# A change to a kernel

A Trainium2 kernel in Tile for eight cores. Each change is traced through the code before it is run; then its result is given, and at the end why.

## The inputs

From the reference program:

~~~python
D_MODEL = 1024
BATCH = 1
SEQ = 1024
DEPTH = 2
GRID_W = 64
CTX_LEN = 256
N_BRANCH = 4
BRANCH_W = 256
EPS = 1e-6
ROPE_BASE = 10000.0
BLOCK = 128
NEG_INF = -1e30
POOL_WINDOWS = (2, 4, 8, 16)
POOL_GROUP = BRANCH_W // len(POOL_WINDOWS)
MLA_HEADS = 4
MLA_NOPE = 64
MLA_ROPE = 32
MLA_V = 64
MLA_Q_RANK = 192
MLA_KV_RANK = 128
DIFF_HEADS = 4
DIFF_QK = 32
DIFF_V = 2 * DIFF_QK
SWA_HEADS = 4
SWA_KV_HEADS = 2
SWA_HEAD = 64
SWA_WINDOW = 128
SPLITS = (
    ('pool_in', BRANCH_W),
    ('mla_cq', MLA_Q_RANK),
    ('mla_ckv', MLA_KV_RANK),
    ('mla_kr', MLA_ROPE),
    ('diff_q', DIFF_HEADS * 2 * DIFF_QK),
    ('diff_k', DIFF_HEADS * 2 * DIFF_QK),
    ('diff_v', DIFF_HEADS * DIFF_V),
    ('swa_q', SWA_HEADS * SWA_HEAD),
    ('swa_k', SWA_KV_HEADS * SWA_HEAD),
    ('swa_v', SWA_KV_HEADS * SWA_HEAD),
    ('gates', N_BRANCH * BRANCH_W),
    ('merge', N_BRANCH * D_MODEL),
)
IN_COLS = sum(w for _, w in SPLITS)
_drawn_inputs = setup_float32
def setup_float32(seed: int = 0) -> dict:
    key = jax.random.key(0)
    ks = jax.random.split(key, 24)
    L = DEPTH
    def nrm(k, shape, s):
        return jax.random.normal(k, shape, jnp.float32) * s
    return {
        'x': nrm(ks[0], (BATCH, SEQ, D_MODEL), 1.0),
        'c': nrm(ks[1], (BATCH, D_MODEL), 1.0),
        'ctx': nrm(ks[2], (BATCH, CTX_LEN, D_MODEL), 1.0),
        'c_ctx': nrm(ks[3], (D_MODEL,), 1.0),
        'w_mod': nrm(ks[4], (L, D_MODEL, 3 * D_MODEL), 0.5 * D_MODEL ** -0.5),
        'b_mod': nrm(ks[5], (L, 3 * D_MODEL), 0.01),
        'g_pre': 1.0 + nrm(ks[6], (L, D_MODEL), 0.05),
        'g_post': 1.0 + nrm(ks[7], (L, D_MODEL), 0.05),
        'w_in': nrm(ks[8], (L, D_MODEL, IN_COLS), D_MODEL ** -0.5),
        'w_pool': nrm(ks[9], (L, len(POOL_WINDOWS), POOL_GROUP, POOL_GROUP), POOL_GROUP ** -0.5),
        's_pool': 1.0 + nrm(ks[10], (L, BRANCH_W), 0.05),
        'g_cq': 1.0 + nrm(ks[11], (L, MLA_Q_RANK), 0.05),
        'w_uq': nrm(ks[12], (L, MLA_Q_RANK, MLA_HEADS * (MLA_NOPE + MLA_ROPE)), MLA_Q_RANK ** -0.5),
        'g_ckv': 1.0 + nrm(ks[13], (L, MLA_KV_RANK), 0.05),
        'w_uk': nrm(ks[14], (L, MLA_KV_RANK, MLA_HEADS * MLA_NOPE), MLA_KV_RANK ** -0.5),
        'w_uv': nrm(ks[15], (L, MLA_KV_RANK, MLA_HEADS * MLA_V), MLA_KV_RANK ** -0.5),
        'lam_q1': nrm(ks[16], (L, DIFF_QK), 0.1),
        'lam_k1': nrm(ks[17], (L, DIFF_QK), 0.1),
        'lam_q2': nrm(ks[18], (L, DIFF_QK), 0.1),
        'lam_k2': nrm(ks[19], (L, DIFF_QK), 0.1),
        'g_diff': 1.0 + nrm(ks[20], (L, DIFF_V), 0.05),
        'sink': nrm(ks[21], (L, SWA_HEADS), 0.5),
        'w_br': nrm(ks[22], (L, N_BRANCH, BRANCH_W, D_MODEL), BRANCH_W ** -0.5),
        'w_out': nrm(ks[23], (L, D_MODEL, D_MODEL), D_MODEL ** -0.5),
    }
def setup_float32(seed=0):
    import zlib
    import numpy as np
    out = dict(_drawn_inputs(seed))
    spreads = {}
    factors = {'b_mod': 3.038,
     'g_post': 2.801,
     's_pool': 3.756,
     'g_cq': 8.0,
     'g_ckv': 8.0,
     'lam_q1': 4.642,
     'lam_q2': 5.247,
     'lam_k2': 5.109,
     'g_diff': 4.497,
     'sink': 64.0}
    for name, (base, spread) in spreads.items():
        noise = np.random.default_rng([zlib.crc32(name.encode()), seed]).standard_normal(out[name].shape)
        drawn = base * np.exp(spread * noise) if base else spread * noise
        out[name] = __import__('jax').numpy.asarray(drawn.astype(out[name].dtype))
    for name, factor in factors.items():
        out[name] = (out[name] * factor).astype(out[name].dtype)
    return out
def setup_inputs():
    return {k: jnp.asarray(v).astype(jnp.bfloat16) for k, v in setup_float32(0).items()}
~~~

## The kernel

This version passes the check below. Parts that the changes do not touch are left out, as marked.

~~~python
import math
import numpy as np
import ml_dtypes
import concourse.bass as bass
from concourse import mybir
A = mybir.ActivationFunctionType
O = mybir.AluOpType
X = mybir.AxisListType.X
BF = mybir.dt.bfloat16
HF = mybir.dt.float16
F32 = mybir.dt.float32
AXES = ("core_a", "core_b", "hbm")
GRP = [list(range(8))]
EPS = 1e-6
NEG = -1e30
def input_shard_spec():
    return {
        "x": (None, AXES, None),
        "ctx": (None, AXES, None),
        "w_mod": (None, None, AXES),
        "b_mod": (None, AXES),
        "w_br": (None, None, None, AXES),
    }
def _rot(dim, total, lo=0):
    m = np.zeros((128, 128), np.float32)
    h = dim // 2
    for base in range(lo, total, dim):
        for i in range(h):
            m[base + i + h, base + i] = -1.0
            m[base + i, base + i + h] = 1.0
    return m
def _rope(tok, dim):
    n = dim // 4
    inv = np.exp(-math.log(10000.0) * np.arange(n, dtype=np.float32) / n).astype(np.float32)
    row = (tok // 64).astype(np.float32)
    col = (tok % 64).astype(np.float32)
    ang = np.concatenate([row[:, None] * inv, col[:, None] * inv], axis=-1)
    return np.cos(ang), np.sin(ang)
def _common():
    bs = np.zeros((128, 128), np.float32)
    for p in range(128):
        for q in range(128):
            bs[p, q] = 1.0 if p % 32 == q % 32 else 0.0
    return np.concatenate([np.eye(128, dtype=np.float32), _rot(32, 128), _rot(64, 128), _rot(32, 96, 64), bs], axis=1)
def _rope_tables():
    out = np.zeros((8, 128, 6, 160), np.float32)
    kr = np.zeros((8, 128, 2, 32), np.float32)
    for c in range(8):
        tok = c * 128 + np.arange(128)
        for ti, (dim, total, lo) in enumerate(((32, 128, 0), (64, 128, 0), (32, 96, 64))):
            cs, sn = _rope(tok, dim)
            cT = np.ones((128, 160), np.float32)
            sT = np.zeros((128, 160), np.float32)
            for p in range(lo, total):
                j = (p - lo) % dim % (dim // 2)
                cT[p, :128] = cs[:, j]
                sT[p, :128] = sn[:, j]
            out[c, :, 2 * ti] = cT
            out[c, :, 2 * ti + 1] = sT
        cs, sn = _rope(tok, 32)
        kr[c, :, 0] = np.concatenate([cs, cs], axis=1)
        kr[c, :, 1] = np.concatenate([-sn, sn], axis=1)
    return out.reshape(8, 128, 960), kr.reshape(8, 128, 64)
def _pool_band(n, w):
    b = np.zeros((n, n), np.float32)
    for t in range(n):
        lo = min(max(t - w // 2, 0), n)
        hi = min(max(t - w // 2 + w, 0), n)
        b[lo:hi, t] = 1.0 / (hi - lo)
        b[t, t] -= 1.0
    return b
POOL_IDX = {(0, 0): 0, (0, 1): 1, (3, 2): 2, (3, 3): 3, (3, 4): 4, (7, 6): 5, (7, 7): 6}
def _pool_mask_tables():
    out = np.zeros((8, 128, 11 * 64 + 128 + 512), np.float32)
    for c in range(8):
        g, par = c // 2, c % 2
        w = (2, 4, 8, 16)[g]
        bl = _pool_band(1024, w)
        bc = _pool_band(256, w)
        tb = np.zeros((128, 11, 64), np.float32)
        for (b, bp), i in POOL_IDX.items():
            o = b * 128 + par * 64
            tb[:, i] = bl[bp * 128:(bp + 1) * 128, o:o + 64]
        for j in range(2):
            cols = np.concatenate([np.arange(16) + r * 32 + par * 16 for r in range(4 * j, 4 * j + 4)])
            for jp in range(2):
                tb[:, 7 + 2 * j + jp] = bc[jp * 128:(jp + 1) * 128][:, cols]
        out[c, :, :704] = tb.reshape(128, 704)
        j = np.arange(128)[:, None]
        t = np.arange(64)[None, :] + par * 64
        left = np.where(j <= t, 0.0, NEG)
        right = np.where(j >= t, 0.0, NEG)
        out[c, :, 704:768] = left
        out[c, :, 768:832] = right
        mq = np.full((128, 4, 128), NEG, np.float32)
        mq[0:64, 0] = right.T
        mq[0:64, 1] = 0.0
        mq[0:64, 2] = left.T
        mq[64:128, 1] = right.T
        mq[64:128, 2] = 0.0
        mq[64:128, 3] = left.T
        out[c, :, 832:] = mq.reshape(128, 512)
    return out
def _bc(ap, axis, n):
    ap = ap.unsqueeze(axis)
    shape = list(ap.shape)
    shape[axis] = n
    return ap.broadcast_to(shape)
def kernel(tc, ins, outs):
    nc = tc.nc
    with (
        nc.allow_low_precision(reason="bf16 operands, fp32 accumulation"),
        tc.sbuf_pool(name="sb", bufs=1) as sb,
        tc.psum_pool(name="ps", bufs=1) as pp,
    ):
        _body(tc, nc, ins, outs[0], sb, pp)
def _body(tc, nc, ins, out, sb, pp):
    PE, V, S, G, Q = nc.tensor, nc.vector, nc.scalar, nc.gpsimd, nc.sync
    pid = nc.partition_id()
    gid = pid // 2
    par = pid % 2
    def T(shape, dt, name, bufs=None, tag=None):
        return sb.tile(shape, dt, name=name, tag=tag or name, bufs=bufs or 1)
    def P1(dt=F32, shape=(128, 512)):
        return pp.tile(list(shape), dt, name="b1", tag="b1", bufs=4)
    def P2():
        return pp.tile([128, 2, 512], F32, name="b2", tag="b2", bufs=2)
    hfa = lambda a: np.ascontiguousarray(a).astype(np.float16)
    bfa = lambda a: np.ascontiguousarray(a).astype(ml_dtypes.bfloat16)
    rope_np, kr_np = _rope_tables()
    d_com = nc.inline_tensor(hfa(_common()[:, 0:512]), name="tcommon")
    d_idb = nc.inline_tensor(bfa(np.eye(128)), name="tidb")
    d_rope = nc.inline_tensor(hfa(rope_np), name="trope")
    d_kr = nc.inline_tensor(np.ascontiguousarray(kr_np), name="tkr")
    pm_np = _pool_mask_tables()
    d_pt = nc.inline_tensor(hfa(pm_np[:, :, 0:704]), name="tpool")
    d_mk = nc.inline_tensor(bfa(pm_np[:, :, 704:1344]), name="tmask")
    d_bs = nc.inline_tensor(np.ascontiguousarray(_common()[:, 512:640]), name="tbs")
    VR = T([48, 128], BF, "VR")
    identB = T([128, 128], BF, "identB")
    Q.dma_start(out=VR[0:8, :], in_=ins["c"][0, :].rearrange("(k p) -> k p", p=128))
    S.dma_start(out=VR[8:16, :], in_=ins["c_ctx"][:].rearrange("(k p) -> k p", p=128))
    Q.dma_start(out=VR[16:22, :], in_=ins["b_mod"][:, :].rearrange("l (k p) -> (l k) p", p=128))
    S.dma_start(out=VR[22:38, :], in_=ins["g_pre"][:, :].rearrange("l (k p) -> (l k) p", p=128))
    Q.dma_start(out=identB[:], in_=d_idb[:, :])
    xb = T([128, 1024], BF, "xb", tag="xn")
    xcb = T([128, 256], BF, "xcb")
    S.dma_start(out=xb[:], in_=ins["x"][0])
    for j in range(4):
        S.dma_start(out=xcb[32 * j:32 * j + 32, :], in_=ins["ctx"][0][:, 256 * j:256 * j + 256])
    def ld(dst, src, dep=None, eng=None):
        if dep is not None:
            idx = (slice(0, 1),) + (0,) * (len(dst.shape) - 2) + (slice(0, 1),)
            (eng or V).tensor_copy(dst[idx], dep)
        Q.dma_start(out=dst, in_=src)
    def rstd(dst, ms):
        G.tensor_scalar(ms, ms, EPS, None, O.add)
        G.tensor_tensor(dst, ms, mhalf[:, 0:dst.shape[1]], O.pow)
    def warm(n, rhs):
        pw = P1()
        for _ in range(n):
            PE.matmul(pw[:] if len(rhs.shape) == 2 else pw[:].rearrange("p (a b) -> p a b", b=rhs.shape[2]), ident, rhs, start=True, stop=True)
    def load_wmod(l, tag, size, dep=None):
        w_ = T([128, size], BF, "wmod%d" % l, tag=tag)[:, 0:3072].rearrange("p (k c) -> p k c", k=8)
        ld(w_, ins["w_mod"][l].rearrange("(k p) c -> p k c", p=128), dep)
        return w_
    wmod0 = load_wmod(0, "hA", 10240)
    com = T([128, 512], HF, "com")
    S.dma_start(out=com[:], in_=d_com[:, :])
    ident = com[:, 0:128]
    pmD, pmS, pmM = com[:, 128:256], com[:, 256:384], com[:, 384:512]
    bsf = T([128, 128], F32, "bsf")
    S.dma_start(out=bsf[:], in_=d_bs[:, :])
    vecT = T([128, 48], F32, "vecT")
    pv = P1(BF, (128, 1024))
    PE.transpose(pv[:, 0:38], VR[0:38, :], identB[0:38, 0:38])
    V.tensor_copy(vecT[:, 0:38], pv[:, 0:38])
    tnh = T([128, 16], F32, "tnh")
    cs = T([128, 2, 8], HF, "cs")
    S.activation(tnh[:], vecT[:, 0:16], A.Tanh, scale=0.5)
    V.scalar_tensor_tensor(cs[:].rearrange("p v k -> p (v k)"), tnh[:], 1.0, vecT[:, 0:16], O.add, O.mult)
    def fence(tile_ap, dep, eng=None):
        (eng or V).tensor_copy(tile_ap, dep)
    mods, scls, gatebs = [None, None], [None, None], [None, None]
    def gather(dst, src, pat):
        with tc.collective(replica_groups=GRP, shared_outs=[dst], sems=1) as cc:
            (r,) = cc.sems
            inc = cc.remote_dma_broadcast_einops(dst, src, remote_sem=r, repeat=pat)
            cc.wait_inc(r, inc, acquire=[dst])
    def a2a(dst, src, pat="R p S f -> S p R f"):
        with tc.collective(replica_groups=GRP, shared_outs=[dst], sems=1) as cc:
            (r,) = cc.sems
            inc = cc.remote_dma_broadcast_einops(dst, src, remote_sem=r, rearrange=pat)
            cc.wait_inc(r, inc, acquire=[dst])
    def modulation(l, wmod):
        pm = P1()
        for b in range(3):
            for k in range(8):
                PE.matmul(pm[:, 2 * b:2 * b + 2], wmod[:, k, 128 * b:128 * b + 128], cs[:, :, k], start=(k == 0), stop=(k == 7))
        modT = T([128, 3, 2], F32, "modT")
        V.scalar_tensor_tensor(modT[:], pm[:, 0:6].rearrange("p (a v) -> p a v", v=2), 0.5, _bc(vecT[:, 16 + 3 * l:19 + 3 * l], 2, 2), O.mult, O.add)
        modA = T([128, 8, 6], F32, "modA%d" % l)
        gather(modA[:], modT[:].rearrange("p a v -> p (a v)"), "R p f -> S p R f")
        md = modA[:].rearrange("p r (b v) -> p (r b) v", v=2)
        scl = T([128, 2, 8], F32, "scl%d" % l)
        gb = T([128, 2, 8], HF, "gateb%d" % l)
# ... lines 207 to 221 left out
    PS = T([128, 8, 256], HF, "PS")
# ... lines 223 to 228 left out
    Q.dma_start(out=rope[:].rearrange("p a b -> p (a b)"), in_=d_rope[bass.ds(pid, 1)].rearrange("a p f -> (a p) f"))
    krt = T([128, 2, 32], F32, "krt")
    Q.dma_start(out=krt[:].rearrange("p a b -> p (a b)"), in_=d_kr[bass.ds(pid, 1)].rearrange("a p f -> (a p) f"))
# ... lines 232 to 247 left out
        S.dma_start(out=VR[42:44, :], in_=ins["g_ckv"][:, :])
        S.dma_start(out=VR[44:46, 64:128], in_=ins["g_diff"][:, :])
        S.dma_start(out=VR[46:48, 64:128], in_=ins["s_pool"][:, bass.ds(gid * 64, 64)])
# ... lines 251 to 274 left out
    XS = {"X1": 4160, "X2": 4160, "X3": 1920}
    def XT(name, tag, dt=HF):
        return T([128, XS[tag]], dt, name, tag=tag)[:]
    def load_wq(l, part, dep=None, mid=None, eng=None):
        W = ins["w_in"][l].rearrange("(k p) c -> p k c", p=128)
# ... lines 280 to 306 left out
    def load_small(l, dep=None):
        W = ins["w_in"][l].rearrange("(k p) c -> p k c", p=128)
        wuq = T([128, 2, 384], BF, "wuq")
        ld(wuq[:, 0], ins["w_uq"][l, 0:128], dep)
        ld(wuq[0:64, 1], ins["w_uq"][l, 128:192], dep)
        wuk = T([128, 256], BF, "wuk")
        wuv = T([128, 256], BF, "wuv")
        ld(wuk[:], ins["w_uk"][l], dep)
        ld(wuv[:], ins["w_uv"][l], dep)
        return wuq, wuk, wuv
    def load_gate(l, dep=None):
        W = ins["w_in"][l].rearrange("(k p) c -> p k c", p=128)
        wg = T([128, 8, 4, 64], BF, "wg")
        for i, r in enumerate((1, 2, 3, 0)):
            ld(wg[:, :, i], W[:, :, bass.ds(gid * 64 + (1888 + 256 * r), 64)], dep)
        wp = T([64, 64], BF, "wp")
        ld(wp[:], ins["w_pool"][l, bass.ds(gid, 1)].rearrange("a c d -> (a c) d"), dep)
        return wg, wp
    def load_merge(l, dep=None):
        W = ins["w_in"][l].rearrange("(k p) c -> p k c", p=128)
        wm = T([128, 8, 4, 128], BF, "wm")
        for r in range(4):
            if dep is not None:
                fence(wm[0:1, 0, r, 0:1], dep)
            Q.dma_start(out=wm[:, :, r], in_=W[:, :, bass.ds(pid * 128 + (2912 + 1024 * r), 128)])
        return wm
    def load_wo(l, dep=None):
        wos = []
        for hf in range(2):
            w_ = T([128, 4096 + 64 * hf], BF, "wo%d" % hf, tag="wo" if hf == 0 else "Y2")[:, 0:4096].rearrange("p (k c) -> p k c", k=8)
            if dep is not None:
                fence(w_[0:1, 0, 0:1], dep)
            Q.dma_start(out=w_, in_=ins["w_out"][l].rearrange("(k p) c -> p k c", p=128)[:, :, 512 * hf:512 * hf + 512])
            wos.append(w_)
        return wos
# ... lines 342 to 355 left out
    for l in range(2):
# ... lines 357 to 362 left out
        def wq(k, a, b):
            for lo, hi, t_, o_ in wqs[l]:
                if lo <= a and b <= hi:
                    return t_[:, k, o_ + a - lo:o_ + b - lo]
            raise ValueError((a, b))
# ... lines 368 to 390 left out
        for k in range(8):
            src = pt2[k % 2][:, 64 * k - 64 * (k % 2):64 * k - 64 * (k % 2) + 128]
            if k % 2:
                S.activation(hT[:, k, 0:128], src, A.Identity, scale=scl[:, 0, k:k + 1], bias=mod[:, k, 0:1])
            else:
                V.tensor_scalar(hT[:, k, 0:128], src, scl[:, 0, k:k + 1], mod[:, k, 0:1], O.mult, O.add)
        ptc = P1(HF, (128, 1024))
        tmpc = T([128, 2, 4, 32], F32, "tmpc")
        for c in range(2):
            PE.transpose(ptc[:, 128 * c:128 * c + 128], xnc[:, 128 * c:128 * c + 128], ident)
        for c in range(2):
            sc_c = scl[:, 1].rearrange("p (j c) -> p j c", c=2)[:, :, c]
            sh_c = mod[:, 0:8, 1].rearrange("p (j c) -> p j c", c=2)[:, :, c]
            V.tensor_tensor(tmpc[:, c], ptc[:, 128 * c:128 * c + 128].rearrange("p (j t) -> p j t", j=4), _bc(sc_c, 2, 32), O.mult)
            dst = hT[:].rearrange("p (j c) t -> p j c t", c=2)
            V.tensor_tensor(dst[:, :, c, 128:160], tmpc[:, c], _bc(sh_c, 2, 32), O.add)
        hC = T([128, 8, 4, 32], HF, "hC")
        V.tensor_copy(hC[:], _bc(hT[:, :, 128:160], 2, 4))
        def gather_h():
            hA = T([128, 10240], HF, "hA")[:].rearrange("p (r f) -> p r f", r=8)
            gather(hA, hT[:].rearrange("p k t -> p (k t)"), "R p f -> S p R f")
            return hA.rearrange("p r (k t) -> p r k t", k=8)
        hAv = gather_h()
# ... lines 414 to 442 left out
        def tmain(cols):
            ps = P1()
            for b, c0 in enumerate(cols):
                for k in range(8):
                    PE.matmul(ps[:, 160 * b:160 * b + 160], wq(k, c0, c0 + 128), hT[:, k, :], start=(k == 0), stop=(k == 7))
            return ps
        def trope(cols, pmat, ti, ps):
            n = len(cols)
            za = T([128, 2, 160], HF, "za", 2)
            zs = T([128, 2, 160], HF, "zs", 2)
            cv = _bc(rope[:, 2 * ti], 1, n)
            sv = _bc(rope[:, 2 * ti + 1], 1, n)
            V.tensor_tensor(za[:, 0:n], ps[:, 0:160 * n].rearrange("p (b t) -> p b t", b=n), cv, O.mult)
            V.tensor_tensor(zs[:, 0:n], ps[:, 0:160 * n].rearrange("p (b t) -> p b t", b=n), sv, O.mult)
            p2 = P2()[:, 0]
            PE.matmul(p2[:, 0:160 * n], ident, za[:, 0:n].rearrange("p b t -> p (b t)"), start=True, stop=False)
            PE.matmul(p2[:, 0:160 * n], pmat, zs[:, 0:n].rearrange("p b t -> p (b t)"), start=False, stop=True)
            return p2[:, 0:160 * n].rearrange("p (b t) -> p b t", b=n)
# ... lines 461 to 510 left out
        for h in range(4):
            dst = pq[0:96, h // 2, 160 * (h % 2):160 * (h % 2) + 160]
            for c in range(2):
                kk = 128 if c == 0 else 64
                PE.matmul(dst, wuq[0:kk, c, 96 * h:96 * h + 96], cqT[0:kk, c, :], start=(c == 0), stop=(c == 1))
        zq = T([128, 2, 320], HF, "zq")
        S.copy(zq[0:96], pq[0:96, :, 0:320])
# ... lines 518 to 573 left out
        NQ = 8 * nq
# ... lines 575 to 591 left out
        NT = 1280 if first else 1024
        mgt = []
        msegs = [(0, 512), (512, 1024)] + ([(1024, 1280)] if first else [])
        def mpieces():
            yield from vpieces()
            yield from gpieces()
            mgt.append(T([128, 5120], HF, "mg")[:, 0:4 * NT].rearrange("p (r n) -> p r n", r=4))
            mg = mgt[0]
# ... lines 600 to 609 left out
        def fill(n=1):
            for _ in range(n):
                next(mgen, None)
# ... lines 613 to 619 left out
        NS = (0, 0, 1, 1)
# ... lines 621 to 624 left out
        def qlat(t, i0, i1):
            lo, hi, c = types[t][1], types[t][2], types[t][6]
            return Qc[lo:hi, c, 64 * i0:64 * i1]
        def qctx(t):
            lo, hi, c = types[t][1], types[t][2], types[t][6]
            return Qc[lo:hi, c, 512:640]
        def klat(t, r0, r1):
            K, lo, hi, o = types[t][:4]
            if r1 == r0 + 1:
                return K[lo:hi, r0, o + 80:o + 208]
            return K[lo:hi, r0:r1, o + 80:o + 208]
        def kctx(t, r0, r1):
            lo, hi, c = types[t][1], types[t][2], types[t][6]
            return Kc[lo:hi, c, 32 * r0:32 * r1]
        def negmax_rows(ts):
            n = NS[types[ts[0]][5]]
            pn = P1()
            for i in range(4):
                PE.matmul(pn[:, 128 * i:128 * i + 128], nmT[:, n, i], ident, start=True, stop=True)
            for j, t in enumerate(ts):
                hi, ci = types[t][2], types[t][6]
                (S.copy if j == 0 else V.tensor_copy)(Qc[hi - 1:hi, ci, 0:512], pn[hi - 1:hi, :])
        def kchunk(t, c):
            return klat(t, 4 * c, 4 * c + 4) if c < 2 else kctx(t, 0, 8)
# ... lines 649 to 703 left out
        def maxctx(ts):
# ... lines 705 to 711 left out
            for t in ts:
                K, lo, hi, o, sc, ti, ci = types[t]
                col = hi - 1
                src = pmc[:, slot[t] // 256:slot[t] // 256 + 1]
                if t == "s":
                    V.tensor_scalar(nmT[:, NS[ti], 4, col:col + 1], src, 1.0 / 64, nsink[:, l:l + 1], O.mult, O.min)
                else:
                    V.tensor_scalar(nmT[:, NS[ti], 4, col:col + 1], src, 1.0 / 64, None, O.mult)
            pn = P1()
            for n in sorted({NS[types[t][5]] for t in ts}):
# ... lines 722 to 728 left out
        def vlat(t, r):
            return vr[0][:, r, voff[t]:voff[t] + 65]
        def vctx(t, j):
            return Vc[:, j, voff[t]:voff[t] + 65]
# ... lines 733 to 779 left out
            def blk(ps, off, b):
                lo, hi = max(0, b - 1), min(7, b + 1)
                c0 = off + 64 * (lo - b + 1)
                c1 = off + 64 * (hi - b + 2)
                PE.matmul(ps[:, c0:c1], klat(t, b, b + 1), qlat(t, lo, hi + 1), start=True, stop=False, skip_group_check=True)
                if b > 0:
                    PE.matmul(ps[:, off:off + 64], identB[:], mL, start=False, stop=(b == 7), skip_group_check=True)
                if b < 7:
                    PE.matmul(ps[:, off + 128:off + 192], identB[:], mR, start=False, stop=True, skip_group_check=True)
# ... lines 789 to 819 left out
        YA = T([128, 5, 128], HF, "YA")
        YB = T([128, 5, 64], HF, "YB")
        rcp = T([128, 4, 5], F32, "rcp")
        yg = T([128, 1280], HF, "yg")[:, 0:2 * NQ].rearrange("p (a n) -> p a n", a=2)
        gva = gvq[:, l:l + 1]
        gvb = gvq[:, 2 + l:3 + l]
        def gate_out(rows, pair, src, gvec):
            s = slice(*rows)
            V.scalar_tensor_tensor(yg[s, pair], src[s, 0:NQ], gvec[s], gt[s, pair], O.mult, O.mult)
        def run(g):
            for _ in g:
                fill(1)
        for n, _ in enumerate(maxgen_d()):
            fill(1)
        if first:
            modulation(1, wmod1)
            maxctx(["d0", "s", "d1"])
        wos = load_wo(l, hAv[0:1, 0, 0, 0:1])
        gm = maxgen("m")
        pd0, pd1 = probs_d(gm)
        for _ in gm:
            fill(1)
        if first:
            maxctx(["m"])
        Vc = T([128, 2, 260], HF, "Vc")
        Vrq = vr[0].rearrange("p (j q) f -> p j q f", q=4)
        for q in range(4):
            V.tensor_copy(Vc[32 * q:32 * q + 32], Vrq[32 * q:32 * q + 32, :, q, 260:520])
        o0 = pvmul("d0", *pd0)
        V.reciprocal(rcp[:, 0, 0:nqt], o0[:, 0:nqt, 64])
        t0 = T([128, 5, 64], F32, "t0")
        V.tensor_tensor(t0[:, 0:nqt], o0[:, 0:nqt, 0:64], _bc(rcp[:, 0, 0:nqt], 2, 64), O.mult)
        def ub(b):
            return vr[0][:, b, 195:259]
        pl_sb = T([64, 640], HF, "plsb")
        pp_ = P2()
        ppf = pp_[:].rearrange("p b f -> p (b f)")
        for b in range(8):
            src = [bp for bp in (b - 1, b, b + 1) if 0 <= bp < 8]
            bb = b if b in (0, 7) else 3
            for n, bp in enumerate(src):
                PE.matmul(ppf[0:64, 64 * b:64 * b + 64], ub(bp), ptab[:, POOL_IDX[(bb, bb + bp - b)]], start=(n == 0), stop=(n == len(src) - 1))
        if first:
            for j in range(2):
                for jp in range(2):
                    PE.matmul(ppf[0:64, 512 + 64 * j:576 + 64 * j], Vc[:, jp, 195:259], ptab[:, 7 + 2 * j + jp], start=(jp == 0), stop=(jp == 1))
        npl = 640 if first else 512
        V.tensor_copy(pl_sb[:, 0:npl], ppf[0:64, 0:npl])
        pw = P2()
        pwf = pw[:].rearrange("p b f -> p (b f)")
        PE.matmul(pwf[64:128, 0:512], wp[:], pl_sb[:, 0:512], start=True, stop=True)
        if first:
            PE.matmul(pwf[64:128, 512:640], wp[:], pl_sb[:, 512:640], start=True, stop=True)
        gate_out((64, 128), 1, pwf, gvb)
        if first:
            wg, wp = load_gate(1)
        o1 = pvmul("d1", *pd1)
        V.reciprocal(rcp[:, 1, 0:nqt], o1[:, 0:nqt, 64])
        V.tensor_scalar(rcp[:, 1, 0:nqt], rcp[:, 1, 0:nqt], nlam[:, l:l + 1], None, O.mult)
        t1 = T([128, 5, 64], F32, "t1")
        V.tensor_tensor(t1[:, 0:nqt], o1[:, 0:nqt, 0:64], _bc(rcp[:, 1, 0:nqt], 2, 64), O.mult)
        V.tensor_tensor(t0[:, 0:nqt], t0[:, 0:nqt], t1[:, 0:nqt], O.add)
        V.tensor_tensor(t1[:, 0:nqt], t0[:, 0:nqt], t0[:, 0:nqt], O.mult)
        dss = T([128, 5], F32, "dss")
        drs = T([128, 5], F32, "drs")
        V.tensor_reduce(dss[:, 0:nqt], t1[:, 0:nqt], X, O.add)
        sc2 = (1 - lam_init[l]) ** -2
        V.tensor_scalar(dss[:, 0:nqt], dss[:, 0:nqt], sc2 / 64, EPS * sc2, O.mult, O.add)
        G.tensor_tensor(drs[:, 0:nqt], dss[:, 0:nqt], mhalf[:, 0:nqt], O.pow)
        V.tensor_tensor(YA[:, 0:nqt, 64:128], t0[:, 0:nqt], _bc(drs[:, 0:nqt], 2, 64), O.mult)
        if first:
            load_wq(1, "P")
            load_wq(1, "V")
        gs = maxgen("s")
        pm_ = probs("m", gs)
        for _ in gs:
            fill(1)
        fill(99)
        yAll = T([128, 10240], HF, "yA", tag="hA")[:].rearrange("p (a f) -> p a f", a=2)
        yAv = [yAll[:, a, 0:8 * NQ].rearrange("p (r n) -> p r n", r=8) for a in range(2)]
        def agy(pair):
            gather(yAv[pair], yg[:, pair], "R p f -> S p R f")
        om = pvmul("m", *pm_)
        V.reciprocal(rcp[:, 3, 0:nqt], om[:, 0:nqt, 64])
        V.tensor_tensor(YA[:, 0:nqt, 0:64], om[:, 0:nqt, 0:64], _bc(rcp[:, 3, 0:nqt], 2, 64), O.mult)
        pta = P1(HF, (128, 1024))
        for i in range(nqt):
            PE.transpose(pta[:, 128 * i:128 * i + 128], YA[:, i], ident)
        gate_out((0, 128), 0, pta, gva)
        agy(0)
        if first:
            load_wq(1, "X3", yAv[0][0:1, 0, 0:1], eng=G)
        probs_win()
        ps_ = probs("s")
        os_ = pvmul("s", *ps_)
        es = T([128, 5], F32, "es")
        S.activation(es[:, 0:nqt], nmT[:, 1, 0:nqt, 64], A.Exp, scale=scS * 64, bias=sink[:, l:l + 1])
        V.tensor_tensor(es[:, 0:nqt], es[:, 0:nqt], os_[:, 0:nqt, 64], O.add)
        V.reciprocal(rcp[:, 2, 0:nqt], es[:, 0:nqt])
        V.tensor_tensor(YB[:, 0:nqt], os_[:, 0:nqt, 0:64], _bc(rcp[:, 2, 0:nqt], 2, 64), O.mult)
        ptb = P1(HF, (128, 1024))
        for i in range(nqt):
            PE.transpose(ptb[0:64, 128 * i:128 * i + 128], YB[:, i], ident)
        gate_out((0, 64), 1, ptb, gvb)
        agy(1)
        if first:
            dep1 = yAv[1][0:1, 0, 0:1]
            load_wq(1, "X1", dep1, eng=G)
        gG = T([128, 1024], F32, "gG")
        for hf in range(2):
            pg = P1()
            for k in range(4):
                PE.matmul(pg[:, 128 * k:128 * k + 128], gateb[:, 0, 4 * hf + k:4 * hf + k + 1].broadcast_to([128, 128]), ident, start=True, stop=True)
            V.tensor_tensor(gG[:, 512 * hf:512 * hf + 512], pg[:], gpost[:, 512 * hf:512 * hf + 512], O.mult)
        if first:
            gGc = T([128, 256], F32, "gGc")
            pgc = P1()
            for c in range(2):
                for j in range(4):
                    PE.matmul(pgc[32 * j:32 * j + 32, 128 * c:128 * c + 128], gateb[:, 1, 2 * j + c:2 * j + c + 1].broadcast_to([128, 32]), ident, start=True, stop=True)
            V.tensor_tensor(gGc[:], pgc[:, 0:256], gpostc[:], O.mult)
        nt = 160 if first else 128
        msd = T([128, 8, 160], HF, "msd", tag="hT")[:, :, 0:nt]
        mg = mgt[0]
        accA = P2()
        acc = []
        steps = [(pair, si) for pair in range(2) for si in range(len(msegs))]
        def br_mm(pair, si):
            pb = [P1(), P1()]
            for pa in ((si,) if si < 2 else (0, 1)):
                for g4 in range(4):
                    for h in range(2):
                        s = slice(64 * h, 64 * h + 64)
                        if si < 2:
                            PE.matmul(pb[h][:, 0:512], wbr[s, pair, g4], yAv[pair][s, 2 * g4 + pa, 0:512], start=(g4 == 0), stop=(g4 == 3))
                        else:
                            PE.matmul(pb[h][:, 0:256].rearrange("p (r a t) -> p r a t", a=2, t=16)[:, :, pa], wbr[s, pair, g4],
                                      yAv[pair][s, 2 * g4 + pa, 512:640].rearrange("p (r t) -> p r t", r=8), start=(g4 == 0), stop=(g4 == 3))
            a0, a1 = msegs[si]
            tms = []
            for h in range(2):
                tm = T([128, 512], HF, "tm", 4)
                V.scalar_tensor_tensor(tm[:, 0:a1 - a0], mg[:, ((1, 2), (3, 0))[pair][h], a0:a1], 1.0, pb[h][:, 0:a1 - a0], O.add, O.mult)
                tms.append(tm)
            return tms
        def br_acc(pair, si, tms):
            n = msegs[si][1] - msegs[si][0]
            if pair == 0:
                acc.append(accA[:, si] if si < 2 else P2()[:, 0])
            for h in range(2):
                PE.matmul(acc[si][:, 0:n], ident, tms[h][:, 0:n], start=(pair == 0 and h == 0), stop=(pair == 1 and h == 1))
            if pair == 1:
                dst = msd[:, :, 64 * si:64 * si + 64] if si < 2 else msd[:, :, 128:160]
                S.copy(dst, acc[si][:, 0:n].rearrange("p (r t) -> p r t", r=8))
        prev = None
        for st_ in steps:
            tms = br_mm(*st_)
            if prev is not None:
                br_acc(*prev)
            prev = (*st_, tms)
        br_acc(*prev)
        mrc = T([128, 1280], HF, "mrc", tag="yg")[:, 0:8 * nt].rearrange("p (r t) -> p r t", r=8)
        a2a(mrc, msd)
        warm(10, msd[:, 0:4, 0:128])
        st2 = T([128, 2], F32, "st2")
        rs2 = T([128, 2], F32, "rs2")
        if first:
            poc = P1()
            for r in range(8):
                for j in range(4):
                    PE.matmul(poc[32 * j:32 * j + 32, 0:256], mrc[:, r, 128:160], wos[j // 2][:, r, 256 * (j % 2):256 * (j % 2) + 256], start=(r == 0), stop=(r == 7))
            S.activation(junk[:, 0:256], poc[:, 0:256], A.Square, scale=1.0 / 32.0, accum_out=st2[:, 1:2])
            upc = T([128, 256], F32, "upc")
            V.tensor_tensor(upc[:], poc[:, 0:256], gGc[:], O.mult)
        po = P2()
        for hf in range(2):
            for r in range(8):
                PE.matmul(po[:, hf], mrc[:, r, 0:128], wos[hf][:, r], start=(r == 0), stop=(r == 7))
            if first and hf == 0:
                pst = P1()
                PE.matmul(pst[:, 0:1], bsf[:], st2[:, 1:2], start=True, stop=True)
                G_in = T([128, 1], F32, "gin")
                V.tensor_scalar(G_in[:], pst[:, 0:1], EPS, None, O.add)
                G.tensor_tensor(rs2[:, 1:2], G_in[:], mhalf[:, 0:1], O.pow)
        up = T([128, 1024], F32, "up")
        st3 = T([128, 3], F32, "st3")
        for hf in range(2):
            S.activation(junk[:, 512 * hf:512 * hf + 512], po[:, hf], A.Square, scale=1.0 / 32.0, accum_out=st3[:, hf:hf + 1])
            hf = 1 - hf
            V.tensor_tensor(up[:, 512 * hf:512 * hf + 512], po[:, hf], gG[:, 512 * hf:512 * hf + 512], O.mult)
        G.tensor_scalar(st3[:, 2:3], st3[:, 0:1], st3[:, 1:2], EPS, O.add, O.add)
        G.tensor_tensor(rs2[:, 0:1], st3[:, 2:3], mhalf[:, 0:1], O.pow)
        if first:
            V.scalar_tensor_tensor(xc32[:], upc[:], rs2[:, 1:2], xc32[:], O.mult, O.add)
            warm(20, mrc[:, 0:4, 0:128])
            wbr, gpost, gpostc = load_branch(1)
            wm = load_merge(1, mrc[0:1, 0, 0:1])
        else:
            fin = T([128, 1024], BF, "fin", tag="xn")
            V.scalar_tensor_tensor(fin[:], up[:], rs2[:, 0:1], x32[:], O.mult, O.add)
            fA = T([128, 10240], BF, "fA", tag="hA")[:, 0:8192].rearrange("p (r f) -> p r f", r=8)
            gather(fA, fin[:], "R p f -> S p R f")
            Q.dma_start(out=out[0].rearrange("(r p) f -> p r f", p=128), in_=fA)
~~~

## The check

Each version is built for the chip and then run in the instruction-level simulator with its race detector on. The run must end, and the outputs must be finite and agree with the reference within bounds. A version can fail by a data race, a semaphore race, a deadlock, NaN or inf, wrong values, a read of memory that it has not written, or a refusal by the build. The simulator fills memory that was never written with NaN and refuses most reads of bytes that still belong to an earlier tile. Tile gives a tile its slot at its first write; tiles of one tag take their slots in the order in which the code first writes them, while other ready work may be reordered; a deadlock over slots is found when the kernel is built.

## Change 1, to the kernel above

~~~diff
--- before.py
+++ after.py
@@ -3,6 +3,8 @@
 import ml_dtypes
 import concourse.bass as bass
 from concourse import mybir
+from concourse.kernels.custom_comms.operand import DstId, remote_transfer
+from concourse.libnrt import PhysicalAddress, get_dma_mask_from_physical, logical_to_physical_core_id
 A = mybir.ActivationFunctionType
 O = mybir.AluOpType
 X = mybir.AxisListType.X
@@ -1018,5 +1020,19 @@
             fin = T([128, 1024], BF, "fin", tag="xn")
             V.scalar_tensor_tensor(fin[:], up[:], rs2[:, 0:1], x32[:], O.mult, O.add)
             fA = T([128, 10240], BF, "fA", tag="hA")[:, 0:8192].rearrange("p (r f) -> p r f", r=8)
-            gather(fA, fin[:], "R p f -> S p R f")
-            Q.dma_start(out=out[0].rearrange("(r p) f -> p r f", p=128), in_=fA)
+            Q.dma_start(out=out[0, 0:128], in_=fin[:])
+            with tc.collective(replica_groups=GRP, shared_outs=[fA], sems=1) as cc:
+                (r,) = cc.sems
+                for arm in tc.SwitchCoreId([mybir.EngineType.Pool, mybir.EngineType.SP], n=128):
+                    me = arm.logical % 8
+                    base = arm.logical - me
+                    def engines(q):
+                        return get_dma_mask_from_physical(logical_to_physical_core_id(base + q, 0), logical_to_physical_core_id(base, 0))
+                    if me:
+                        to = PhysicalAddress.from_phys(logical_to_physical_core_id(base, 0))
+                        cc.remote_dma_fused([remote_transfer(dst_ids=[DstId(rid=to.rid, pnc=to.pnc)], dma_engine_mask=engines(me),
+                                                             remote_sem=r.sem, src=fin[:], dst=fA[:, me])])
+                    else:
+                        cc.wait_entry_barrier(synchronizes=[fA])
+                        cc.wait_inc(r, sum(engines(q).bit_count() for q in range(1, 8)), acquire=[fA])
+                        Q.dma_start(out=out[0, 128:1024].rearrange("(r p) f -> p r f", p=128), in_=fA[:, 1:8])
~~~

### Trace

1. The diff, hunk by hunk.
 - Imports: `DstId`, `remote_transfer`, `PhysicalAddress`, `get_dma_mask_from_physical`, `logical_to_physical_core_id`. No memory is touched.
 - Removed: `gather(fA, fin[:], "R p f -> S p R f")` and the whole-output `Q.dma_start`.
 - Added: a DMA on SP from `fin` to `out[0, 0:128]`, run on every core.
 - Added: a collective with `shared_outs=[fA]` and one semaphore `r`. Inside it is a switch over 128 core ids on Pool and SP.
 - Sending arms (`me` from 1 to 7): one fused remote DMA from `fin` to slot `fA[:, me]`.
 - Receiving arm (`me` 0): an entry-barrier wait, a wait on `r`, then a DMA of `fA[:, 1:8]` to `out[0, 128:1024]`.
 - Tiles `fin` (tag `xn`) and `fA` (tag `hA`) are unchanged in shape and tag. No PSUM is touched.

2. Shapes of the plain DMAs. `fin` is [128, 1024] BF and `out[0, 0:128]` is 128 rows of 1024. `out[0, 128:1024]` has 896 rows, so `"(r p) f -> p r f"` with p=128 gives r=7 and a view [128, 7, 1024]. `fA[:, 1:8]` is [128, 7, 1024] of BF.
 Row 128 (first) maps to r=0, p=0, which is slot 1; row 512 (middle) maps to r=3, slot 4; row 1023 (last) maps to r=6, p=127, slot 7. The former copy put slot r at rows 128r to 128r+127, so the layout agrees.
 DMA legality: SBUF to DRAM, same dtype, partition as dim 0 of the SBUF side. No cast is made, so the SP queue can carry both DMAs.

3. Who writes each slot that core 0 reads?
 - On core 0, `arm.logical` is 0, so `base = 0` and the else branch runs. It reads slots 1 to 7 only.
 - Core 1 has `me = 1` and writes `dst=fA[:, 1]`.
 - Core 4 writes slot 4, and core 7 writes slot 7.
 - Slot 0 is never written, but the rows it used to supply now come from `Q.dma_start(out=out[0, 0:128], in_=fin[:])`, which on core 0 is core 0's own token block.
 Each slot that is read therefore has exactly one writer, of full [128, 1024] extent. The suspicion of an unwritten slot 0 closes on `in_=fA[:, 1:8]`.

4. Is the semaphore target consistent with the increments? A sender uses `dma_engine_mask=engines(me)`. The receiver waits for `sum(engines(q).bit_count() for q in range(1, 8))`. Both call the same function with source `base + q` and destination `base`.
 With n_q bits for source q, the target is n_1 + ... + n_7. The Trainium skill's page on DMA states that each participating engine posts its own strongly ordered +1 after its data. If each masked engine posts one, all seven sources are needed to meet the target.
 Six complete sources plus part of the seventh stay below it. No source can contribute more than its mask, so early completions of one transfer cannot stand in for another's. The ordinary local rule of 16 per DMA does not appear here; the passing helper too takes its amount from a returned `inc`, not from a literal 16. The printed lines do not show whether the fused call also fills up to 16; the explicit `bit_count` is the only statement of its convention.

5. Does closure timing spoil the masks? `engines` is redefined for each arm and called inside the same arm, so `base` has the current value. For arm 13, `me = 5` and `base = 8`: source 13, destination 8. For arm 127, `me = 7` and `base = 120`. The 128 ids match the node size of 16 chips with 8 cores. An eight-core run takes one group of arms.

6. Can a remote write arrive while core 0 still uses the old bytes of tag `hA`?
 `fA` takes the slot of `yAll`, which the `br_mm` matmuls read through `yAv`. Declaring `shared_outs=[fA]` puts `fA` under the collective, as the removed helper did with `dst`. Peers wait for the ready signals of a collective, and core 0 signals for `fA`.
 Core 0 sends nothing in this collective, so it has no send of its own to consume the peers' entry signals. The line `cc.wait_entry_barrier(synchronizes=[fA])` supplies that wait before `wait_inc`. On cores 1 to 7 the fused remote DMA is the operation that stands behind the barrier. The printed lines show no missing side.

7. Is the read after arrival ordered? `cc.wait_inc(..., acquire=[fA])` precedes `Q.dma_start(... in_=fA[:, 1:8])` in the same arm. Tile sees the acquire as the access that produces `fA` and draws the edge to the DMA on SP. The arm lists `mybir.EngineType.Pool` and `mybir.EngineType.SP`, and `Q` is `nc.sync`, so the DMA is on a listed engine. No vector or scalar instruction sits in an arm.

8. Is `fin` stable while it is read? Its writer is `V.scalar_tensor_tensor(fin[:], up[:], rs2[:, 0:1], x32[:], ...)`, and both readers, the local DMA and the remote one, depend on it through Tile. Two reads together are harmless, and nothing writes tag `xn` afterwards. The two DMAs into `out` cover rows 0 to 127 and 128 to 1023, so they have no common byte and need no order between them.

9. Could the switch deadlock? A core takes one arm. Senders wait only for readiness; core 0 waits for readiness and then for seven arrivals. Core 0's readiness does not depend on a sender's data, so no cycle appears. The removed gather also made cores 1 to 7 wait for data, but with no reader of `fA` there that wait has no consumer left.

10. What do the outputs of cores 1 to 7 hold? On core 3, `out[0, 0:128]` receives tokens 384 to 511, and rows 128 to 1023 are not written. Before the change every core wrote all 1024 rows.
 If each core's copy were compared, this would be NaN or wrong values on seven cores. The code declares shards only for inputs, and the output is one full array that every core used to write identically. Nothing printed names which copy is read. On core 0 the array is complete and correct. The added lines make core 0's array the kernel's sole result, and that is coherent if the result is read from the first core. Step 10 therefore leaves a real conditional risk, not a proven failure.

11. Build-time risk. Each remote operand is an SBUF slice [128, 1024] starting at partition 0, with matching dtype and size on both sides. SBUF use does not grow, since `fA` keeps 10240 elements under `hA`. The change does not touch the lines in `gpieces`, `load_branch` and the other omitted helpers.

12. Weighing. Shapes, slot ownership, the arrival target and the order on core 0 close. Two things stay conditional: the copy of the output that is compared (step 10), and the per-engine increment convention of the fused call (step 4). The riskiest new access is core 0's read of `fA[:, 1:8]`, closed by `cc.wait_inc(r, sum(...), acquire=[fA])`. The forecast is a pass, with moderate confidence; if it fails, unwritten output rows on the other cores are the likeliest cause.

Verdict before the run: it passes the check (chance of passing: 60 in 100).

### Result

The version passed the check.

## Why change 1 passed

A near version read memory that it had not written, or went out of bounds:

~~~text
concourse.bass_interp.WorkerFailure: Worker process crashed during simulation: 2 (exit code 1), 3 (exit code 1), 4 (exit code 1), 5 (exit code 1), 7 (exit code 1)
Worker 2 raised RuntimeError: Attempt to read data for sbuf tensor fA_2793 (id: 244) accessed memory that's potentially conflicting with
- hA_1767 (line 125, id: 171)
- yA_2537 (line 125, id: 226)
~~~

From that version to this one:

~~~diff
--- before.py
+++ after.py
@@ -1024,5 +1024,5 @@
             with tc.collective(replica_groups=GRP, shared_outs=[fA], sems=1) as cc:
                 (r,) = cc.sems
-                for arm in tc.SwitchCoreId([mybir.EngineType.Pool], n=128):
+                for arm in tc.SwitchCoreId([mybir.EngineType.Pool, mybir.EngineType.SP], n=128):
                     me = arm.logical % 8
                     base = arm.logical - me
@@ -1036,3 +1036,3 @@
                         cc.wait_entry_barrier(synchronizes=[fA])
                         cc.wait_inc(r, sum(engines(q).bit_count() for q in range(1, 8)), acquire=[fA])
-            Q.dma_start(out=out[0, 128:1024].rearrange("(r p) f -> p r f", p=128), in_=fA[:, 1:8])
+                        Q.dma_start(out=out[0, 128:1024].rearrange("(r p) f -> p r f", p=128), in_=fA[:, 1:8])
~~~

The likeliest break was the final read of `fA`. Only core 0 receives data in it: the sending arms write `dst=fA[:, me]` remotely and never their own copy. The line that keeps this right is `Q.dma_start(out=out[0, 128:1024]...., in_=fA[:, 1:8])` standing inside the `else` arm, with `mybir.EngineType.SP` listed so that SP branches too.

In the near version that DMA stood after the join and the switch listed only Pool, so every core read slots 1 to 7 of `fA`. On cores 1 to 7 nothing had written those bytes as `fA`. The message lists crashes of workers 2, 3, 4, 5 and 7, and for worker 2 it names the earlier tiles of tag `hA` whose bytes they still were, `hA_1767` and `yA_2537`. The simulator refused the read, as its rule about an earlier tile's bytes requires.

On core 0 the read is ordered by `acquire=[fA]`: `cc.wait_inc` itself only declares the count, and a later read of `fA` inside that arm waits for that arm's count. The target is the sum of the mask bit counts of cores 1 to 7, all seven senders. Rows 0 to 127 come from core 0's `fin`. The pass shows that the rows left unwritten on the other cores do not fail the check.

On a chip. No chip run of this version is shown, and a pass in the simulator leaves that open.

The trace in hindsight. The forecast was right. Steps 3 and 7 decided it: seven slots, one writer each, and the acquired read inside the arm.

Step 9 is loose: "core 0 waits for readiness and then for seven arrivals" can be read as making `wait_inc` a wait of the core. It executes nothing; only later accesses of `fA`, here the DMA on SP, wait for the count, and the kernel's end waits for announced counts.

Step 9 noted that the other cores have no reader of `fA`, yet did not draw from it why the read must sit in the arm.

Steps 4, 6 and 10 left doubts. The pass settles in the simulator that the mask counts meet the target, that the barrier arrangement is accepted, and that the other cores' unwritten rows do not fail the check.

To carry over. When an all-core gather becomes a push to one core, check that every read of the destination runs only in the receiving core's arm, on an engine the switch lists, and that its `acquire=` names that buffer.
